# A change to a kernel

A Trainium2 kernel in raw Bass. Each change is traced through the code before it is run; then its result is given, and at the end why.

## The inputs

From the reference program:

~~~python
D_MODEL = 1024
BATCH = 1
SEQ = 512
DEPTH = 1
N_META = 16
ATT_HEADS = 4
ATT_HEAD_DIM = 64
ATT_V_DIM = 2 * ATT_HEAD_DIM
REC_HEADS = 4
REC_DK = 128
REC_DV = 128
ATT_WIDTH = ATT_HEADS * ATT_V_DIM
REC_WIDTH = REC_HEADS * REC_DV
MIX_WIDTH = ATT_WIDTH + REC_WIDTH
COL_SIZES = (
    ATT_HEADS * 2 * ATT_HEAD_DIM,
    ATT_HEADS * 2 * ATT_HEAD_DIM,
    ATT_WIDTH,
    REC_HEADS * REC_DK,
    REC_HEADS * REC_DK,
    REC_WIDTH,
    REC_WIDTH,
)
IN_COLS = sum(COL_SIZES)
SPLIT_POINTS = tuple(int(v) for v in np.cumsum(COL_SIZES)[:-1])
Q_BLOCK = 128
REC_CHUNK = 64
ROPE_THETA = 10000.0
PEER_HEADS = 8
PEER_QUERY_DIM = 256
N_KEYS = 128
N_EXPERTS = N_KEYS * N_KEYS
PEER_TOPK = 16
PEER_BLOCK = 128
EPS = 1e-6
CHUNK = 64
N_HEADS_SB = 8
HEAD_DIM_SB = 64
D_SB = N_HEADS_SB * HEAD_DIM_SB
N_GROUPS_SGU = 8
GROUP_DIM_SGU = 64
D_SGU = N_GROUPS_SGU * GROUP_DIM_SGU
SGU_CHUNK = 128
IN_WIDTHS = (D_SB, D_SB, D_SB, D_SB, D_SGU, D_SGU, D_SGU, D_MODEL, D_MODEL)
def setup_inputs(seed=0):
    out = dict(first_inputs(seed))
    for name, value in second_inputs(seed + 1).items():
        if name != "x":
            out[name + "_2"] = value
    return out
def setup_inputs(seed=0):
    import zlib
    import numpy as np
    out = dict(_drawn_inputs(seed))
    spreads = {}
    factors = {'rec_norm_w': 9.238,
     'diff_lambda_k2': 5.903,
     'diff_subln_w': 2.716,
     'sgu_ln_g_2': 3.324,
     'sgu_ln_b_2': 3.339,
     'b_spatial_2': 2.982,
     'diff_lambda_q1': 2.971,
     'ffn_norm_w': 3.597}
    for name, (base, spread) in spreads.items():
        noise = np.random.default_rng([zlib.crc32(name.encode()), seed]).standard_normal(out[name].shape)
        drawn = base * np.exp(spread * noise) if base else spread * noise
        out[name] = __import__('jax').numpy.asarray(drawn.astype(out[name].dtype))
    for name, factor in factors.items():
        out[name] = (out[name] * factor).astype(out[name].dtype)
    return out
~~~

## The kernel

This version passes the check below. Parts that the changes do not touch are left out, as marked.

~~~python
from contextlib import ExitStack
import numpy as np
import concourse.bass as bass
from concourse import mybir
ALU = mybir.AluOpType
ACT = mybir.ActivationFunctionType
AXX = mybir.AxisListType.X
F32 = mybir.dt.float32
U32 = mybir.dt.uint32
I32 = mybir.dt.int32
P = 128
D = 1024
KT = D // P
SEQ = 512
NB = SEQ // P
NM = 16
T = NM + SEQ
W = 512
HA, DH = 4, 64
HR = 4
LEVELS = 7
HP = 8
NK = 128
TOP = 16
SLOTS = HP * TOP
RING = 8
H2, DH2 = 8, 64
NG, GC = 8, 64
EPS = 1e-6
NEG = -1e30
FMIN = -3.4028234663852886e38
LAM0 = 0.2
RA = RB = 3
CHUNKS = ["ak", "av", "rf", "ri", "aq", "rq", "rg", "o0", "o1", "p0", "p1", "p2", "p3",
          "q2", "k2", "v2", "za", "ub", "vb", "zb", "ga0", "ga1", "gb0", "gb1", "up0", "up1", "w0", "w1"]
WIN_AT = {"aq": 0, "ak": 1, "av": 2, "rq": 3, "rf": 4, "ri": 5, "rg": 6}
WIN2_AT = {n: i for i, n in enumerate(["q2", "k2", "v2", "za", "ub", "vb", "zb", "ga0", "ga1", "gb0", "gb1"])}
JOBS_A = [("ak", 5), ("av", 5), ("rf", 5), ("ri", 5), ("aq", 4), ("rq", 4), ("rg", 4)]
JOBS_B = [("trA", 10), ("rotk", 5), ("rotq", 4)]
# ... lines 40 to 66 left out
def ends(jobs):
    at, out = 0, {}
    for name, n in jobs:
        at += n
        out[name] = at
    return out
A_END = ends(JOBS_A)
B_END = ends(JOBS_B)
class Arena:
    def __init__(self, tensor, at, end):
        self.tensor, self.at, self.end = tensor, at, end
    def take(self, n):
        ap = self.tensor[:, self.at:self.at + n]
        self.at += n
        assert self.at <= self.end, (self.at, self.end)
        return ap
def cut(ap, *dims):
    names = "abcd"[:len(dims)]
    return ap.rearrange(f"p ({' '.join(names)}) -> p {' '.join(names)}", **dict(zip(names, dims)))
def build(nc, t, out):
    ctx = ExitStack()
    with ctx:
        def sb(name, words, dt=F32):
            return ctx.enter_context(nc.sbuf_tensor(name, [P, words], dt))
        def sem(name):
            return ctx.enter_context(nc.semaphore(name))
        pa = [ctx.enter_context(nc.psum_tensor(f"pa{i}", [P, 512], F32)) for i in range(RA)]
        pb = [ctx.enter_context(nc.psum_tensor(f"pb{i}", [P, 512], F32)) for i in range(RB)]
        py = [ctx.enter_context(nc.psum_tensor(f"py{i}", [P, 512], F32)) for i in range(2)]
        ident = sb("ident", P)[:, :]
        h = cut(sb("h", NB * D)[:, :], NB, D)
        wbuf = cut(sb("wbuf", 2 * KT * W)[:, :], 2, KT, W)
        small = Arena(sb("small", 768), 0, 768)
        KB = 256
        area = sb("area", 39700)
# ... lines 102 to 148 left out
        AT = cut(p1.take(NB * W), NB, W)
        o_rec = cut(p1.take(NB * W), NB, W)
        S = p1.take(W)
# ... lines 152 to 160 left out
        wT = cut(p1.take(2 * 640), 2, 640)
        mixT = cut(area[:, word(_qr):word(_qr) + KT * SEQ], KT, SEQ)
        sq = S
        p2 = Arena(area, 0, 39700)
        xn = cut(p2.take(NB * D), NB, D)
        _xnt = p2.take(KT * SEQ)
        xnT = cut(_xnt, KT, SEQ)
        qp = cut(p2.take(4 * SEQ), 4, SEQ)
        skT = cut(p2.take(2 * HP * NK), 2 * HP, NK)
        tk = Arena(area, word(_xnt), word(_xnt) + 8192)
        sc = cut(p2.take(NB * 2 * HP * NK), NB, 2 * HP, NK)
        ur = cut(p2.take(RING * D), RING, D)
        vr_ = cut(p2.take(RING * D), RING, D)
        ffnw = p2.take(D)
        dg = cut(p2.take(RING * P), RING, P)
        hid = cut(tk.take(2 * SLOTS), 2, SLOTS)
        idxu = cut(tk.take(2 * SLOTS).bitcast(I32), 2, SLOTS)
        iru = cut(p2.take(2 * RING).bitcast(I32), 2, RING)
        irv = cut(p2.take(2 * RING).bitcast(I32), 2, RING)
        d8 = p2.take(RING)
        dots = tk.take(SLOTS)
        gate = cut(tk.take(2 * SLOTS), 2, SLOTS)
        sv = cut(tk.take(2 * HP * TOP), 2 * HP, TOP)
        si = cut(tk.take(2 * HP * TOP).bitcast(U32), 2 * HP, TOP)
        sif = cut(tk.take(2 * HP * TOP), 2 * HP, TOP)
        s2 = tk.take(NK)
        cand = cut(tk.take(HP * TOP * TOP), HP, TOP, TOP)
        c2 = tk.take(TOP * TOP)
        ts_ = cut(tk.take(HP * TOP), HP, TOP)
        pos = cut(tk.take(HP * TOP).bitcast(U32), HP, TOP)
        pi = cut(tk.take(HP * TOP).bitcast(U32), HP, TOP)
        pif = cut(tk.take(2 * HP * TOP), 2, HP * TOP)
        oh = tk.take(HP * TOP * TOP)
        e01 = cut(tk.take(2 * HP * TOP), 2, HP * TOP)
        gsum = tk.take(2 * HP)
        iota = small.take(TOP)
        finw1 = tk.take(D)
        zero = p2.take(P)
        p3 = Arena(area, 0, 39700)
        _ht = p3.take(KT * SEQ)
        hT = cut(_ht, KT, SEQ)
        o2 = cut(_ht[:, 0:NB * W], NB, W)
        _q2 = p3.take(2 * 4 * SEQ)
        q2T = cut(_q2[:, 0:2048], 4, SEQ)
        k2T = cut(_q2[:, 2048:4096], 4, SEQ)
        mT = cut(_q2, KT, SEQ)
        v2 = cut(p3.take(NB * W), NB, W)
# ... lines 208 to 237 left out
        a_full, a_free = sem("a_full"), sem("a_free")
        b_full, b_free = sem("b_full"), sem("b_free")
        act_s, dve_s = sem("act_s"), sem("dve_s")
        pool_s = sem("pool_s")
# ... lines 242 to 250 left out
        fv = sem("fv")
        u_free, v_free = sem("u_free"), sem("v_free")
        u_full = [sem(f"u_full{i}") for i in range(RING)]
        v_full = [sem(f"v_full{i}") for i in range(RING)]
        idx_ready, dots_ready, hid_ready = sem("idx_ready"), sem("dots_ready"), sem("hid_ready")
        gexp, gmax = sem("gexp"), sem("gmax")
        dg_ready = sem("dg_ready")
# ... lines 258 to 264 left out
        CP = 16 * 2
        CQ = 16 * 4
        @block.sync
        def _(sp):
# ... lines 269 to 275 left out
            for n, c in enumerate(CHUNKS):
                slot = wbuf[:, n % 2, :, :]
                if n >= 2:
                    last = CHUNKS[n - 2]
                    if last in A_END:
                        sp.wait_ge(a_full, A_END[last])
                    else:
                        sp.wait_ge(b_full, B_END[last])
# ... lines 284 to 301 left out
                if c == "p0":
                    sp.wait_ge(b_free, B_END["o1"])
                    sp.dma_start(skT, t["skT"]).then_inc(ld_p, 16)
                    sp.dma_start(ffnw, t["ffnw"].broadcast_to([P, D])).then_inc(ld_p, 16)
                if c == "k2":
                    sp.wait_ge(a_free, A_END["sc3"])
                    sp.dma_start(finw1, t["finw1"].broadcast_to([P, D])).then_inc(ld_p, 16)
                    sp.wait_ge(h1_done, 1)
                    sp.dma_start(lng, t["lng"].broadcast_to([P, W])).then_inc(ld_q, 16)
# ... lines 311 to 318 left out
        def _(pe):
            na, nb, nw, wl = [0], [0], [0], [0, 0]
            def a_bank():
                n = na[0]
                if n >= RA:
                    pe.wait_ge(a_free, n - RA + 1)
                na[0] += 1
                return pa[n % RA]
            def b_bank():
                n = nb[0]
                if n >= RB:
                    pe.wait_ge(b_free, n - RB + 1)
                nb[0] += 1
                return pb[n % RB]
            def chunk(n_dma=1):
                n = nw[0]
                wl[n % 2] += 16 * n_dma
                pe.wait_ge(w_in_sem[n % 2], wl[n % 2])
                nw[0] += 1
                return wbuf[:, n % 2, :, :]
            def at(name_a=None, name_b=None):
                if name_a:
                    assert na[0] == A_END[name_a], (name_a, na[0], A_END[name_a])
                if name_b:
                    assert nb[0] == B_END[name_b], (name_b, nb[0], B_END[name_b])
            def mm(o, l, r, start, stop):
                return nc.tensor.matmul(o, l, r, start=start, stop=stop, skip_group_check=True)
            def cols_real(w, src, lo, bank):
                for i in range(4):
                    ps = bank()
                    for k in range(KT):
                        last = mm(ps[:, 0:SEQ], w[:, k, P * i:P * (i + 1)], src[:, k, lo:lo + SEQ], k == 0, k == KT - 1)
                    last.then_inc(a_full, 1)
                return last
            def cols_meta(w):
                ps = a_bank()
                for i in range(4):
                    for k in range(KT):
                        last = mm(ps[:, NM * i:NM * (i + 1)], w[:, k, P * i:P * (i + 1)], aT[:, k, 0:NM],
                                  k == 0, k == KT - 1)
                last.then_inc(a_full, 1)
                return last
            def rows_real(w, src, lo):
                for b in range(NB):
                    ps = a_bank()
                    for k in range(KT):
                        last = mm(ps[:, :], src[:, k, lo + P * b:lo + P * (b + 1)], w[:, k, :], k == 0, k == KT - 1)
                    last.then_inc(a_full, 1)
            def rows_meta(w):
                ps = a_bank()
                for k in range(KT):
                    last = mm(ps[0:NM, :], aT[:, k, 0:NM], w[:, k, :], k == 0, k == KT - 1)
                last.then_inc(a_full, 1)
# ... lines 372 to 390 left out
            for i in range(HA):
                mm(b_bank()[:, 0:SEQ], rotm, raw[:, i, NM:T], True, True).then_inc(b_full, 1)
            ps = b_bank()
            for i in range(HA):
# ... lines 395 to 406 left out
            cols_real(w, aT, NM, a_bank)
            pe.wait_ge(a_free, A_END["aq"])
            for i in range(HA):
                mm(b_bank()[:, 0:SEQ], rotm, raw[:, i, NM:T], True, True).then_inc(b_full, 1)
            w = chunk()
            rows_real(w, aT, NM)
# ... lines 413 to 415 left out
            def scores(b, hh):
                lo = NM if b == NB - 1 else 0
                for part in range(2):
                    rows = slice(DH * part, DH * (part + 1))
                    mm(b_bank()[:, 0:NM + P * (b + 1) - lo], qT[rows, hh, P * b:P * (b + 1)],
                       kT[rows, hh, lo:NM + P * (b + 1)], True, True).then_inc(b_full, 1)
                for part in range(2 if lo else 0):
                    rows = slice(DH * part, DH * (part + 1))
                    mm(b_bank()[:, 0:NM], qT[rows, hh, P * b:P * (b + 1)], kT[rows, hh, 0:NM],
                       True, True).then_inc(b_full, 1)
            def sums(n, b, hh):
                pe.wait_ge(wt_ready, n + 1)
                ww = wts[:, n % 2, :]
                tiles = [ww[:, 0:P]] + [ww[:, NM + P * j:NM + P * (j + 1)] for j in range(b + 1)]
                for lo in range(0, len(tiles), 4):
# ... lines 431 to 433 left out
                    last.then_inc(a_full, 1)
                pe.wait_ge(a_free, A_END[f"wt{b}{hh}"])
                ps = a_bank()
                vcols = slice(P * hh, P * (hh + 1))
# ... lines 438 to 460 left out
            for b in [4] + list(range(NB)):
# ... lines 462 to 465 left out
                last.then_inc(a_full, 1)
            pe.wait_ge(a_free, A_END["kdt"])
            ps = b_bank()
            for hh in range(HR):
# ... lines 470 to 505 left out
            for b in range(NB):
                pe.wait_ge(xn_done, b + 1)
                for g in range(2):
# ... lines 509 to 512 left out
                    last.then_inc(a_full, 1)
            pe.wait_ge(a_free, A_END["xnt"])
            pe.wait_ge(ld_p, CP)
            for i in range(4):
                w = chunk()
                cols_real(w, xnT, 0, a_bank)
                pe.wait_ge(a_free, A_END[f"p{i}"])
                for b in range(NB):
                    ps = a_bank()
                    for j in range(4):
                        last = mm(ps[:, P * j:P * (j + 1)], qp[:, j, P * b:P * (b + 1)], skT[:, 4 * i + j, :], True, True)
                    last.then_inc(a_full, 1)
                at(f"sc{i}")
            for b in range(NB):
                if b:
                    pe.wait_ge(y_free, b)
                for c in range(2):
                    mm(py[c][:, :], ident, h[:, b, W * c:W * (c + 1)], True, False)
                with pe.Fori(0, SLOTS // RING) as it:
                    for s in range(RING):
                        if s % 4 == 0:
                            pe.wait_ge(dg_ready, it * 2 + (b * (SLOTS // 4) + s // 4 + 1))
                        pe.wait_ge(v_full[s], it * 16 + (b * (SLOTS // RING) * 16 + 16))
                        for c in range(2):
                            last = nc.tensor.matmul(py[c][:, :], dg[:, s, :], vr_[:, s, W * c:W * (c + 1)],
                                                    start=False, stop=False, skip_group_check=True)
                        last.then_inc(v_free, 1)
                for c in range(2):
                    last = mm(py[c][:, :], zero, h[:, b, W * c:W * (c + 1)], False, True)
                last.then_inc(y_full, 1)
            for b in range(NB):
                pe.wait_ge(rows_done, 5 + b + 1)
                for g in range(2):
                    ps = b_bank()
                    for k in range(4):
                        last = nc.tensor.transpose(ps[:, P * k:P * (k + 1)],
# ... lines 549 to 559 left out
            def scores2(b, hh):
                rows = slice(DH2 * (hh % 2), DH2 * (hh % 2 + 1))
                mm(b_bank()[:, 0:P * (b + 1)], q2T[rows, hh // 2, P * b:P * (b + 1)], k2T[rows, hh // 2, 0:P * (b + 1)],
                   True, True).then_inc(b_full, 1)
            scores2(*pairs2[0])
            for n, (b, hh) in enumerate(pairs2):
# ... lines 566 to 571 left out
                last.then_inc(a_full, 1)
                pe.wait_ge(a_free, A_END[f"w2{b}{hh}"])
                ps = a_bank()
                for j in range(b + 1):
# ... lines 576 to 593 left out
            at("yt")
            pe.wait_ge(a_free, A_END["yt"])
            for j in range(2):
                w = chunk(2)
# ... lines 598 to 613 left out
            at("mt")
            pe.wait_ge(a_free, A_END["mt"])
            for j in range(2):
                w = chunk()
# ... lines 618 to 624 left out
        def _(act):
            na, own = [0], [0]
            fn = nc.scalar.activation
            def bank():
                act.wait_ge(a_full, na[0] + 1)
                na[0] += 1
                return pa[(na[0] - 1) % RA]
            def step(ins):
                own[0] += 1
                ins.then_inc(act_s, 1)
                act.wait_ge(act_s, own[0])
            def empty(dst, func=ACT.Copy, cols=slice(0, 512), rows=slice(0, P), scale=1.0, view=None):
                ps = bank()[rows, cols]
                if view:
                    ps = view(ps)
                fn(dst, ps, func, scale=scale).then_inc(a_free, 1)
            act.wait_ge(ld_x, 32)
            act.wait_ge(dve_s, 1)
            for b in range(NB):
                fn(an[:, b, :], h[:, b, :], ACT.Square, accum_out=ss[:, b:b + 1])
# ... lines 645 to 695 left out
            for l in range(LEVELS):
# ... lines 697 to 699 left out
                fn(e3[:, :, half:], e3[:, :, half:], ACT.Exp)
                fn(e3[:, :, 0:half], e3[:, :, 0:half], ACT.Exp, scale=-1.0).then_inc(ex_done, 1)
            act.wait_ge(d_done, LEVELS + 1)
            fn(ex, ex, ACT.Exp)
# ... lines 704 to 717 left out
            act.wait_ge(ms_done, 4)
            fn(rt[:, 0:NB], ss[:, 0:NB], ACT.Sqrt).then_inc(rt_done, 1)
            for b in range(NB):
                for g in range(2):
                    empty(xnT[:, 4 * g:4 * g + 4, P * b:P * (b + 1)], view=lambda x: cut(x, 4, P))
            for i in range(4):
                for j in range(4):
                    empty(qp[:, j, :])
                for b in range(NB):
                    empty(sc[:, b, 4 * i:4 * i + 4, :], view=lambda x: cut(x, 4, P))
            for b in range(NB + 1):
                if b < NB:
                    act.wait_ge(gmax, b + 1)
                    fn(gate[:, b % 2, :], gate[:, b % 2, :], ACT.Exp).then_inc(gexp, 1)
                if b < NB:
                    act.wait_ge(dots_ready, b + 1)
                    fn(dots, dots, ACT.Gelu).then_inc(hid_ready, 1)
            act.wait_ge(y_free, NB)
            for b in range(NB):
                last = fn(xn[:, b, :], h[:, b, :], ACT.Square, accum_out=ss[:, b:b + 1])
            last.then_inc(sq_done, 1)
            act.wait_ge(ms_done, 5)
            fn(rt[:, 0:NB], ss[:, 0:NB], ACT.Sqrt).then_inc(rt_done, 1)
            act.wait_ge(h1_done, 1)
            for b in range(NB):
                last = fn(an2[:, b, :], h[:, b, :], ACT.Square, accum_out=ss[:, b:b + 1])
# ... lines 744 to 792 left out
        def _(dve):
            nb_, own = [0], [0]
            V = nc.vector
            def bank():
                dve.wait_ge(b_full, nb_[0] + 1)
                nb_[0] += 1
                return pb[(nb_[0] - 1) % RB]
            def emptied(ins):
                ins.then_inc(b_free, 1)
                dve.wait_ge(b_free, nb_[0])
            def step(ins):
                own[0] += 1
                ins.then_inc(dve_s, 1)
                dve.wait_ge(dve_s, own[0])
            def mean_root(k, n, count):
                V.tensor_scalar(ss[:, 0:n], ss[:, 0:n], 1.0 / count, EPS, ALU.mult, ALU.add).then_inc(ms_done, 1)
                dve.wait_ge(rt_done, k)
                V.reciprocal(rs[:, 0:n], rt[:, 0:n]).then_inc(rs_done, 1)
                dve.wait_ge(rs_done, k)
            def copy_level(l):
                for b in range(NB):
                    emptied(V.copy_predicated(cut(AT[:, b, :], HR, P),
                                              masks[:, l, :].bitcast(I32).unsqueeze(1).broadcast_to([P, HR, P]),
                                              cut(bank()[:, :], HR, P)))
# ... lines 817 to 825 left out
            step(V.reduce_sum(lamt[:, 0:1], lam_in[:, 0, :], AXX))
            V.reduce_sum(lamt[:, 1:2], lam_in[:, 2, :], AXX).then_inc(prm_d, 1)
            V.memset(kmt, 0.0)
            V.memset(S, 0.0)
# ... lines 830 to 837 left out
            for b in [4] + list(range(NB)):
                n = NM if b == 4 else P
                lo = 0 if b == 4 else NM + P * b
                for g in range(2):
                    ps = cut(bank()[:, :], 4, P)[:, :, 0:n]
                    emptied(V.tensor_tensor(aT[:, 4 * g:4 * g + 4, lo:lo + n], ps,
                                    normw[:, 4 * g:4 * g + 4].unsqueeze(2).broadcast_to([P, 4, n]), ALU.mult))
            dve.wait_ge(a_free, A_END["ak"])
            step(V.tensor_tensor(kT, raw, cosT.unsqueeze(1).broadcast_to([P, HA, T]), ALU.mult))
            for i in range(HA):
# ... lines 848 to 853 left out
            emptied(V.tensor_tensor(kT[:, :, 0:NM], kT[:, :, 0:NM], cut(St[:, 0:HA * NM], HA, NM), ALU.add))
            dve.wait_ge(a_free, A_END["rf"])
            for i in range(HR):
                for x in (_kr[:, SEQ * i:SEQ * (i + 1)], kmt[:, NM * i:NM * (i + 1)]):
# ... lines 858 to 870 left out
            step(last)
            dve.wait_ge(a_free, A_END["aq"])
            step(V.tensor_tensor(qT, raw[:, :, NM:T], cosT[:, NM:T].unsqueeze(1).broadcast_to([P, HA, SEQ]), ALU.mult))
            for i in range(HA):
# ... lines 875 to 878 left out
            for b in range(NB):
                nk = NM + P * (b + 1)
                dl = NM + P * b
                for hh in range(HA):
# ... lines 883 to 891 left out
                    step(V.tensor_reduce(mx[:, 0, :], es[:, :, 0:nk], AXX, ALU.max))
                    V.tensor_scalar(nm[:, 0, :], mx[:, 0, :], -(DH ** -0.5), None, ALU.mult).then_inc(mx_done, 1)
                    dve.wait_ge(e_done, n + 1)
                    step(V.reciprocal(rr[:, 0, :], rsum[:, 0, :]))
                    step(V.tensor_scalar(rr[:, 0, 1:2], rr[:, 0, 1:2], lam, -1.0, ALU.mult, ALU.mult))
                    if n >= 2:
                        dve.wait_ge(a_free, A_END[f"wt{(n - 2) // HA}{(n - 2) % HA}"])
                    step(V.tensor_scalar(es[:, 0, 0:nk], es[:, 0, 0:nk], rr[:, 0, 0:1], None, ALU.mult))
                    V.scalar_tensor_tensor(wts[:, n % 2, 0:nk], es[:, 1, 0:nk], rr[:, 0, 1:2], es[:, 0, 0:nk],
                                           ALU.mult, ALU.add).then_inc(wt_ready, 1)
                    n += 1
            for l in range(LEVELS):
# ... lines 904 to 917 left out
                V.tensor_tensor(x3[:, :, half:], e3[:, :, half:], q3[:, :, half:], ALU.mult)
                V.tensor_tensor(x3[:, :, 0:half], e3[:, :, 0:half], k3[:, :, 0:half], ALU.mult).then_inc(x_ready, 1)
            for l in (LEVELS - 1, LEVELS):
                copy_level(l)
# ... lines 922 to 925 left out
            V.tensor_tensor(ex.rearrange("p (n s) -> p n s", s=P), c3[:, :, P - 1:P].broadcast_to([P, HR * NB, P]), c3,
                            ALU.subtract).then_inc(d_done, 1)
            dve.wait_ge(ex_done, LEVELS + 1)
            V.tensor_tensor(_qr, _qr, x0, ALU.mult)
# ... lines 930 to 935 left out
            for b in range(NB - 1):
                ps = bank()
                dve.wait_ge(a_full, A_END[f"ro{b}"])
                elb = el[:, 0:16].rearrange("p (h b) -> p h b", b=NB)[:, :, b:b + 1].broadcast_to([P, HR, P])
                step(V.tensor_tensor(cut(S, HR, P), cut(S, HR, P), elb, ALU.mult))
# ... lines 941 to 943 left out
            for k, (rows, end) in enumerate(((o_att, "o33"), (o_rec, "ro3"))):
                dve.wait_ge(a_free, A_END[end])
                flat = (o_att, o_rec)[k].rearrange("p b n -> p (b n)")
                step(V.tensor_tensor(cum, flat, flat, ALU.mult))
# ... lines 948 to 964 left out
                for b in range(NB):
                    emptied(V.tensor_tensor(h[:, b, W * j:W * (j + 1)], h[:, b, W * j:W * (j + 1)], bank()[:, :], ALU.add))
            dve.wait_ge(sq_done, 2)
            mean_root(4, NB, D)
            dve.wait_ge(ld_p, CP)
            for b in range(NB):
                V.scalar_tensor_tensor(xn[:, b, :], h[:, b, :], rs[:, b:b + 1], ffnw, ALU.mult, ALU.mult)\
                    .then_inc(xn_done, 1)
            dve.wait_ge(xn_done, NB)
            dve.wait_ge(a_free, A_END["sc3"])
            def topk(b):
                for i in range(2 * HP):
                    row = sc[:, b, i, :]
                    step(V.max(sv[:, i, 0:8], row))
                    V.max_index(si[:, i, 0:8], sv[:, i, 0:8], row)
                    step(V.match_replace(s2, sv[:, i, 0:8], row, FMIN))
                    step(V.max(sv[:, i, 8:16], s2))
                    step(V.max_index(si[:, i, 8:16], sv[:, i, 8:16], s2))
                step(V.tensor_copy(sif, si))
                sv2 = sv.rearrange("p (h a) k -> p h a k", a=2)
                sf2 = sif.rearrange("p (h a) k -> p h a k", a=2)
                dims = [P, HP, TOP, TOP]
                step(V.tensor_tensor(cand, sv2[:, :, 0, :].unsqueeze(3).broadcast_to(dims),
                                     sv2[:, :, 1, :].unsqueeze(2).broadcast_to(dims), ALU.add))
                for i in range(HP):
                    row = cand[:, i, :, :].rearrange("p a b -> p (a b)")
                    step(V.max(ts_[:, i, 0:8], row))
                    V.max_index(pos[:, i, 0:8], ts_[:, i, 0:8], row)
                    step(V.match_replace(c2, ts_[:, i, 0:8], row, FMIN))
                    step(V.max(ts_[:, i, 8:16], c2))
                    step(V.max_index(pos[:, i, 8:16], ts_[:, i, 8:16], c2))
                g3 = cut(gate[:, b % 2, :], HP, TOP)
                V.tensor_tensor(g3, ts_, ts_[:, :, 0:1].broadcast_to([P, HP, TOP]), ALU.subtract).then_inc(gmax, 1)
                for a in range(2):
                    if a == 0:
                        step(V.tensor_scalar(pi, pos, 4, None, ALU.logical_shift_right))
                    else:
                        step(V.tensor_scalar(pi, pos, TOP - 1, None, ALU.bitwise_and))
                    step(V.tensor_copy(cut(pif[:, a, :], HP, TOP), pi))
                    o4 = cut(oh, HP, TOP, TOP)
                    step(V.tensor_tensor(cut(oh, SLOTS, TOP), pif[:, a, :].unsqueeze(2).broadcast_to([P, SLOTS, TOP]),
                                         iota.unsqueeze(1).broadcast_to([P, SLOTS, TOP]), ALU.is_equal))
                    step(V.tensor_tensor(o4, o4, sf2[:, :, a, :].unsqueeze(2).broadcast_to(dims), ALU.mult))
                    step(V.tensor_reduce(e01[:, a, :], cut(oh, SLOTS, TOP), AXX, ALU.add))
                V.scalar_tensor_tensor(idxu[:, b % 2, :], e01[:, 0, :], float(NK), e01[:, 1, :], ALU.mult, ALU.add)\
                    .then_inc(idx_ready, 1)
                dve.wait_ge(gexp, b + 1)
                step(V.tensor_reduce(gsum[:, 0:HP], g3, AXX, ALU.add))
                step(V.reciprocal(gsum[:, HP:2 * HP], gsum[:, 0:HP]))
                step(V.tensor_tensor(g3, g3, gsum[:, HP:2 * HP].unsqueeze(2).broadcast_to([P, HP, TOP]), ALU.mult))
            V.memset(zero, 0.0).then_inc(v_free, RING)
            V.memset(d8, 0.0).then_inc(u_free, RING)
            dve.wait_ge(u_free, RING)
            for stage in range(NB + 1):
                if stage < NB:
                    topk(stage)
                bb, bv = stage, stage - 1
                with dve.Fori(0, SLOTS // RING) as it:
                    if stage < NB:
                        for s in range(RING):
                            dve.wait_ge(u_full[s], it * 16 + (bb * (SLOTS // RING) * 16 + 16))
                            V.tensor_tensor_reduce(ur[:, s, :], ur[:, s, :], xn[:, bb, :], 1.0, 0.0, ALU.mult, ALU.add,
                                                   d8[:, s:s + 1]).then_inc(u_free, 1)
                        dve.wait_ge(u_free, it * RING + (RING + bb * SLOTS + RING))
                        V.tensor_copy(dots[:, bass.ds(it * RING, RING)], d8).then_inc(fv, 1)
                        dve.wait_ge(fv, it + (bb * (SLOTS // RING) + 1))
                    if stage:
                        for half in range(2):
                            dve.wait_ge(v_free, it * RING + (bv * SLOTS + 4 * half + 4))
                            V.tensor_tensor(dg[:, 4 * half:4 * half + 4, :], ident.unsqueeze(1).broadcast_to([P, 4, P]),
                                            hid[:, bv % 2, bass.ds(it * RING + 4 * half, 4)].unsqueeze(2)
                                            .broadcast_to([P, 4, P]), ALU.mult).then_inc(dg_ready, 1)
                if stage < NB:
                    dve.wait_ge(fv, (bb + 1) * (SLOTS // RING))
                    V.memset(d8, 0.0).then_inc(dots_ready, 1)
                    dve.wait_ge(hid_ready, bb + 1)
                    step(V.tensor_tensor(hid[:, bb % 2, :], dots, gate[:, bb % 2, :], ALU.mult))
                if stage:
                    dve.wait_ge(y_full, stage)
                    for c in range(2):
                        last = V.tensor_copy(h[:, bv, W * c:W * (c + 1)], py[c][:, :])
                    last.then_inc(y_free, 1)
            dve.wait_ge(sq_done, 3)
            mean_root(5, NB, D)
            dve.wait_ge(ld_p, CP + 16)
            for b in range(NB):
                last = V.scalar_tensor_tensor(h[:, b, :], h[:, b, :], rs[:, b:b + 1], finw1, ALU.mult, ALU.mult)
# ... lines 1052 to 1059 left out
            dve.wait_ge(ld_q, CQ)
            dve.wait_ge(a_free, A_END["vb"])
            vflat = vb.rearrange("p b n -> p (b n)")
            NGB = NB * NG
# ... lines 1064 to 1075 left out
            step(V.tensor_tensor(cut(vc, NB, W), cut(vc, NB, W), lng.unsqueeze(1).broadcast_to([P, NB, W]), ALU.mult))
            V.tensor_tensor(vb, cut(vc, NB, W), lnb.unsqueeze(1).broadcast_to([P, NB, W]), ALU.add).then_inc(ln_v, 1)
            step(V.memset(ones, 1.0))
            n = 0
            for b in range(NB):
                nk = P * (b + 1)
                for hh in range(H2):
# ... lines 1083 to 1093 left out
                    step(V.tensor_tensor_scan(rcs[:, 0:nk][:, ::-1], ones[:, 0:nk], rc[:, ::-1], 0.0, ALU.mult, ALU.add))
                    V.tensor_tensor(z[:, 0:nk], z[:, 0:nk], rcs[:, 0:nk], ALU.subtract).then_inc(wl_ready, 1)
                    n += 1
            dve.wait_ge(a_free, A_END["o237"])
            for b in range(NB):
                ps = bank()
# ... lines 1100 to 1121 left out
        def _(pool):
            steps = 0
            for stage in range(NB + 1):
                bu, bv = stage, stage - 1
                if stage < NB:
                    pool.wait_ge(idx_ready, stage + 1)
                per = (stage < NB) + (stage > 0)
                with pool.Fori(0, SLOTS // (2 * RING)) as it:
                    for turn in range(2):
                        at = it * (2 * RING) + turn * RING
                        if stage < NB:
                            nc.gpsimd.tensor_copy(iru[:, turn, :], idxu[:, bu % 2, bass.ds(at, RING)]).then_inc(pool_s, 1)
                        if stage:
                            nc.gpsimd.tensor_copy(irv[:, turn, :], idxu[:, bv % 2, bass.ds(at, RING)]).then_inc(pool_s, 1)
                        pool.wait_ge(pool_s, it * (2 * per) + (steps + per * (turn + 1)))
                        nc.gpsimd.nop(nofuse=True)
                        for s in range(RING):
                            if stage < NB:
                                pool.wait_ge(u_free, it * (2 * RING) + (bu * SLOTS + turn * RING + s + 1))
                                nc.gpsimd.nop(nofuse=True)
                                nc.gpsimd.indirect_dma_start(ur[:, s, :], None, t["peer_u"], bass.IndirectOffsetOnAxis(
                                    ap=iru[:, turn, s:s + 1].bitcast(U32), axis=0)).then_inc(u_full[s], 16)
                            if stage:
                                pool.wait_ge(v_free, it * (2 * RING) + (bv * SLOTS + turn * RING + s + 1))
                                nc.gpsimd.nop(nofuse=True)
                                nc.gpsimd.indirect_dma_start(vr_[:, s, :], None, t["peer_v"], bass.IndirectOffsetOnAxis(
                                    ap=irv[:, turn, s:s + 1].bitcast(U32), axis=0)).then_inc(v_full[s], 16)
                steps += (SLOTS // RING) * per
def word(ap):
    return ap.offset
def shape_constants():
# ... lines 1153 to 1158 left out
    half = DH // 2
# ... lines 1160 to 1177 left out
def kernel(**inputs):
# ... lines 1179 to 1202 left out
    for name, a in arrays.items():
        a = c(a)
        feed[f"in_{name}"] = a
        t[name] = nc.dram_tensor(f"in_{name}", a.shape, mybir.dt.from_np(a.dtype), kind="ExternalInput").ap()
    out = nc.dram_tensor("out_0", (SEQ, D), F32, kind="ExternalOutput").ap()
# ... lines 1208 to 1211 left out
~~~

## The check

Each version is built for the chip and then run in the instruction-level simulator with its race detector on. The run must end, and the outputs must be finite and agree with the reference within bounds. A version can fail by a data race, a semaphore race, a deadlock, NaN or inf, wrong values, a read of memory that it has not written, or a refusal by the build. The simulator fills memory that was never written with NaN and refuses most reads of bytes that still belong to an earlier tile.

## Change 1, to the kernel above

~~~diff
--- before.py
+++ after.py
@@ -18,12 +18,14 @@
 W = 512
 HA, DH = 4, 64
 HR = 4
+HEAD_STEPS = 24
 LEVELS = 7
 HP = 8
 NK = 128
 TOP = 16
 SLOTS = HP * TOP
 RING = 8
+ROUNDS = SLOTS // RING
 H2, DH2 = 8, 64
 NG, GC = 8, 64
 EPS = 1e-6
@@ -167,35 +169,37 @@
         xnT = cut(_xnt, KT, SEQ)
         qp = cut(p2.take(4 * SEQ), 4, SEQ)
         skT = cut(p2.take(2 * HP * NK), 2 * HP, NK)
-        tk = Arena(area, word(_xnt), word(_xnt) + 8192)
-        sc = cut(p2.take(NB * 2 * HP * NK), NB, 2 * HP, NK)
+        sc = cut(p2.take(NB * 2 * HP * NK), NB, 2 * HP * NK)
         ur = cut(p2.take(RING * D), RING, D)
         vr_ = cut(p2.take(RING * D), RING, D)
-        ffnw = p2.take(D)
-        dg = cut(p2.take(RING * P), RING, P)
-        hid = cut(tk.take(2 * SLOTS), 2, SLOTS)
-        idxu = cut(tk.take(2 * SLOTS).bitcast(I32), 2, SLOTS)
+        _ffn = p2.take(D)
+        ffnw = _ffn
+        dg = cut(_xnt[:, 0:2 * RING * P], 2, RING, P)
+        finw1 = _xnt[:, 2 * RING * P:2 * RING * P + D]
+        hid = cut(p2.take(2 * SLOTS), 2, SLOTS)
+        idxu = cut(p2.take(3 * SLOTS).bitcast(I32), 3, SLOTS)
+        gate = cut(p2.take(2 * SLOTS), 2, SLOTS)
+        dots = p2.take(SLOTS)
         iru = cut(p2.take(2 * RING).bitcast(I32), 2, RING)
         irv = cut(p2.take(2 * RING).bitcast(I32), 2, RING)
         d8 = p2.take(RING)
-        dots = tk.take(SLOTS)
-        gate = cut(tk.take(2 * SLOTS), 2, SLOTS)
-        sv = cut(tk.take(2 * HP * TOP), 2 * HP, TOP)
-        si = cut(tk.take(2 * HP * TOP).bitcast(U32), 2 * HP, TOP)
-        sif = cut(tk.take(2 * HP * TOP), 2 * HP, TOP)
+        gsum = p2.take(2 * HP)
+        zero = p2.take(P)
+        mark = p2.take(2)
+        iota = small.take(TOP)
+        tk = Arena(area, word(_ffn), word(_ffn) + D)
+        rows2 = cut(tk.take(2 * NK), 2, NK)
         s2 = tk.take(NK)
-        cand = cut(tk.take(HP * TOP * TOP), HP, TOP, TOP)
-        c2 = tk.take(TOP * TOP)
-        ts_ = cut(tk.take(HP * TOP), HP, TOP)
-        pos = cut(tk.take(HP * TOP).bitcast(U32), HP, TOP)
-        pi = cut(tk.take(HP * TOP).bitcast(U32), HP, TOP)
-        pif = cut(tk.take(2 * HP * TOP), 2, HP * TOP)
-        oh = tk.take(HP * TOP * TOP)
-        e01 = cut(tk.take(2 * HP * TOP), 2, HP * TOP)
-        gsum = tk.take(2 * HP)
-        iota = small.take(TOP)
-        finw1 = tk.take(D)
-        zero = p2.take(P)
+        sv = cut(tk.take(2 * TOP), 2, TOP)
+        si = cut(tk.take(2 * TOP).bitcast(U32), 2, TOP)
+        sif = cut(tk.take(2 * TOP), 2, TOP)
+        cand = tk.take(TOP * TOP)
+        top_s = tk.take(TOP)
+        pos = tk.take(TOP).bitcast(U32)
+        pi = tk.take(TOP).bitcast(U32)
+        e01 = cut(tk.take(2 * TOP), 2, TOP)
+        c2 = rows2.rearrange("p a k -> p (a k)")
+        oh = cut(c2, TOP, TOP)
         p3 = Arena(area, 0, 39700)
         _ht = p3.take(KT * SEQ)
         hT = cut(_ht, KT, SEQ)
@@ -528,15 +532,15 @@
                     pe.wait_ge(y_free, b)
                 for c in range(2):
                     mm(py[c][:, :], ident, h[:, b, W * c:W * (c + 1)], True, False)
-                with pe.Fori(0, SLOTS // RING) as it:
-                    for s in range(RING):
-                        if s % 4 == 0:
-                            pe.wait_ge(dg_ready, it * 2 + (b * (SLOTS // 4) + s // 4 + 1))
-                        pe.wait_ge(v_full[s], it * 16 + (b * (SLOTS // RING) * 16 + 16))
-                        for c in range(2):
-                            last = nc.tensor.matmul(py[c][:, :], dg[:, s, :], vr_[:, s, W * c:W * (c + 1)],
-                                                    start=False, stop=False, skip_group_check=True)
-                        last.then_inc(v_free, 1)
+                with pe.Fori(0, ROUNDS // 2) as it:
+                    for turn in range(2):
+                        pe.wait_ge(dg_ready, it * 2 + (b * ROUNDS + turn + 1))
+                        for s in range(RING):
+                            pe.wait_ge(v_full[s], it * 32 + (b * ROUNDS * 16 + 16 * turn + 16))
+                            for c in range(2):
+                                last = nc.tensor.matmul(py[c][:, :], dg[:, turn, s, :], vr_[:, s, W * c:W * (c + 1)],
+                                                        start=False, stop=False, skip_group_check=True)
+                            last.then_inc(v_free, 1)
                 for c in range(2):
                     last = mm(py[c][:, :], zero, h[:, b, W * c:W * (c + 1)], False, True)
                 last.then_inc(y_full, 1)
@@ -724,14 +728,14 @@
                 for j in range(4):
                     empty(qp[:, j, :])
                 for b in range(NB):
-                    empty(sc[:, b, 4 * i:4 * i + 4, :], view=lambda x: cut(x, 4, P))
+                    empty(sc[:, b, W * i:W * (i + 1)])
             for b in range(NB + 1):
+                if b:
+                    act.wait_ge(dots_ready, b)
+                    fn(dots, dots, ACT.Gelu).then_inc(hid_ready, 1)
                 if b < NB:
                     act.wait_ge(gmax, b + 1)
                     fn(gate[:, b % 2, :], gate[:, b % 2, :], ACT.Exp).then_inc(gexp, 1)
-                if b < NB:
-                    act.wait_ge(dots_ready, b + 1)
-                    fn(dots, dots, ACT.Gelu).then_inc(hid_ready, 1)
             act.wait_ge(y_free, NB)
             for b in range(NB):
                 last = fn(xn[:, b, :], h[:, b, :], ACT.Square, accum_out=ss[:, b:b + 1])
@@ -800,10 +804,14 @@
             def emptied(ins):
                 ins.then_inc(b_free, 1)
                 dve.wait_ge(b_free, nb_[0])
-            def step(ins):
+            def step(ins, it=None):
                 own[0] += 1
                 ins.then_inc(dve_s, 1)
-                dve.wait_ge(dve_s, own[0])
+                if it is None:
+                    dve.wait_ge(dve_s, own[0])
+                else:
+                    dve.wait_ge(dve_s, it * HEAD_STEPS + own[0])
+                    V.nop(nofuse=True)
             def mean_root(k, n, count):
                 V.tensor_scalar(ss[:, 0:n], ss[:, 0:n], 1.0 / count, EPS, ALU.mult, ALU.add).then_inc(ms_done, 1)
                 dve.wait_ge(rt_done, k)
@@ -971,74 +979,93 @@
                 V.scalar_tensor_tensor(xn[:, b, :], h[:, b, :], rs[:, b:b + 1], ffnw, ALU.mult, ALU.mult)\
                     .then_inc(xn_done, 1)
             dve.wait_ge(xn_done, NB)
-            dve.wait_ge(a_free, A_END["sc3"])
-            def topk(b):
-                for i in range(2 * HP):
-                    row = sc[:, b, i, :]
-                    step(V.max(sv[:, i, 0:8], row))
-                    V.max_index(si[:, i, 0:8], sv[:, i, 0:8], row)
-                    step(V.match_replace(s2, sv[:, i, 0:8], row, FMIN))
-                    step(V.max(sv[:, i, 8:16], s2))
-                    step(V.max_index(si[:, i, 8:16], sv[:, i, 8:16], s2))
-                step(V.tensor_copy(sif, si))
-                sv2 = sv.rearrange("p (h a) k -> p h a k", a=2)
-                sf2 = sif.rearrange("p (h a) k -> p h a k", a=2)
-                dims = [P, HP, TOP, TOP]
-                step(V.tensor_tensor(cand, sv2[:, :, 0, :].unsqueeze(3).broadcast_to(dims),
-                                     sv2[:, :, 1, :].unsqueeze(2).broadcast_to(dims), ALU.add))
-                for i in range(HP):
-                    row = cand[:, i, :, :].rearrange("p a b -> p (a b)")
-                    step(V.max(ts_[:, i, 0:8], row))
-                    V.max_index(pos[:, i, 0:8], ts_[:, i, 0:8], row)
-                    step(V.match_replace(c2, ts_[:, i, 0:8], row, FMIN))
-                    step(V.max(ts_[:, i, 8:16], c2))
-                    step(V.max_index(pos[:, i, 8:16], ts_[:, i, 8:16], c2))
-                g3 = cut(gate[:, b % 2, :], HP, TOP)
-                V.tensor_tensor(g3, ts_, ts_[:, :, 0:1].broadcast_to([P, HP, TOP]), ALU.subtract).then_inc(gmax, 1)
+            def best_keys(b, it, first, a):
+                if a == 0:
+                    step(V.tensor_copy(rows2.rearrange("p a k -> p (a k)"),
+                                       sc[:, b, bass.ds(it * (2 * NK) + first * 2 * NK, 2 * NK)]), it)
+                step(V.max(sv[:, a, 0:8], rows2[:, a, :]), it)
+                V.max_index(si[:, a, 0:8], sv[:, a, 0:8], rows2[:, a, :])
+                step(V.match_replace(s2, sv[:, a, 0:8], rows2[:, a, :], FMIN), it)
+                step(V.max(sv[:, a, 8:16], s2), it)
+                step(V.max_index(si[:, a, 8:16], sv[:, a, 8:16], s2), it)
+            def best_sums(b, it, first):
+                V.tensor_copy(sif, si)
+                step(V.tensor_tensor(cut(cand, TOP, TOP), sv[:, 0, :].unsqueeze(2).broadcast_to([P, TOP, TOP]),
+                                     sv[:, 1, :].unsqueeze(1).broadcast_to([P, TOP, TOP]), ALU.add), it)
+                step(V.max(top_s[:, 0:8], cand), it)
+                V.max_index(pos[:, 0:8], top_s[:, 0:8], cand)
+                step(V.match_replace(c2, top_s[:, 0:8], cand, FMIN), it)
+                step(V.max(top_s[:, 8:16], c2), it)
+                step(V.max_index(pos[:, 8:16], top_s[:, 8:16], c2), it)
+                step(V.tensor_scalar(gate[:, b % 2, bass.ds(it * TOP + first * TOP, TOP)], top_s, top_s[:, 0:1], None,
+                                     ALU.subtract), it)
+            def experts(b, it, first):
                 for a in range(2):
                     if a == 0:
-                        step(V.tensor_scalar(pi, pos, 4, None, ALU.logical_shift_right))
+                        step(V.tensor_scalar(pi, pos, 4, None, ALU.logical_shift_right), it)
                     else:
-                        step(V.tensor_scalar(pi, pos, TOP - 1, None, ALU.bitwise_and))
-                    step(V.tensor_copy(cut(pif[:, a, :], HP, TOP), pi))
-                    o4 = cut(oh, HP, TOP, TOP)
-                    step(V.tensor_tensor(cut(oh, SLOTS, TOP), pif[:, a, :].unsqueeze(2).broadcast_to([P, SLOTS, TOP]),
-                                         iota.unsqueeze(1).broadcast_to([P, SLOTS, TOP]), ALU.is_equal))
-                    step(V.tensor_tensor(o4, o4, sf2[:, :, a, :].unsqueeze(2).broadcast_to(dims), ALU.mult))
-                    step(V.tensor_reduce(e01[:, a, :], cut(oh, SLOTS, TOP), AXX, ALU.add))
-                V.scalar_tensor_tensor(idxu[:, b % 2, :], e01[:, 0, :], float(NK), e01[:, 1, :], ALU.mult, ALU.add)\
-                    .then_inc(idx_ready, 1)
+                        step(V.tensor_scalar(pi, pos, TOP - 1, None, ALU.bitwise_and), it)
+                    step(V.tensor_tensor(oh, pi.unsqueeze(2).broadcast_to([P, TOP, TOP]),
+                                         iota.unsqueeze(1).broadcast_to([P, TOP, TOP]), ALU.is_equal), it)
+                    step(V.tensor_tensor(oh, oh, sif[:, a, :].unsqueeze(1).broadcast_to([P, TOP, TOP]), ALU.mult), it)
+                    step(V.tensor_reduce(e01[:, a, :], oh, AXX, ALU.add), it)
+                step(V.scalar_tensor_tensor(idxu[:, b % 3, bass.ds(it * TOP + first * TOP, TOP)], e01[:, 0, :],
+                                            float(NK), e01[:, 1, :], ALU.mult, ALU.add), it)
+            def gates(b):
+                V.tensor_copy(mark[:, 1:2], gate[:, b % 2, 0:1]).then_inc(gmax, 1)
                 dve.wait_ge(gexp, b + 1)
+                g3 = cut(gate[:, b % 2, :], HP, TOP)
                 step(V.tensor_reduce(gsum[:, 0:HP], g3, AXX, ALU.add))
                 step(V.reciprocal(gsum[:, HP:2 * HP], gsum[:, 0:HP]))
                 step(V.tensor_tensor(g3, g3, gsum[:, HP:2 * HP].unsqueeze(2).broadcast_to([P, HP, TOP]), ALU.mult))
+            for i in range(4):
+                dve.wait_ge(a_free, A_END[f"sc{i}"])
+                base = own[0]
+                with dve.Fori(0, 2) as it:
+                    best_keys(0, it, 2 * i, 0)
+                    best_keys(0, it, 2 * i, 1)
+                    best_sums(0, it, 2 * i)
+                    experts(0, it, 2 * i)
+                assert own[0] - base == HEAD_STEPS, own[0] - base
+                own[0] += HEAD_STEPS
+            V.tensor_copy(mark[:, 0:1], gate[:, 0, 0:1]).then_inc(idx_ready, 1)
+            gates(0)
             V.memset(zero, 0.0).then_inc(v_free, RING)
             V.memset(d8, 0.0).then_inc(u_free, RING)
             dve.wait_ge(u_free, RING)
             for stage in range(NB + 1):
-                if stage < NB:
-                    topk(stage)
                 bb, bv = stage, stage - 1
-                with dve.Fori(0, SLOTS // RING) as it:
-                    if stage < NB:
-                        for s in range(RING):
-                            dve.wait_ge(u_full[s], it * 16 + (bb * (SLOTS // RING) * 16 + 16))
+                with dve.Fori(0, ROUNDS // 2) as it:
+                    for turn in range(2):
+                        if stage:
+                            dve.wait_ge(v_free, it * (2 * RING) + (bv * SLOTS + turn * RING))
+                            V.tensor_tensor(dg[:, turn, :, :], ident.unsqueeze(1).broadcast_to([P, RING, P]),
+                                            hid[:, bv % 2, bass.ds(it * (2 * RING) + turn * RING, RING)].unsqueeze(2)
+                                            .broadcast_to([P, RING, P]), ALU.mult).then_inc(dg_ready, 1)
+                        for s in range(RING if stage < NB else 0):
+                            dve.wait_ge(u_full[s], it * 32 + (bb * ROUNDS * 16 + 16 * turn + 16))
                             V.tensor_tensor_reduce(ur[:, s, :], ur[:, s, :], xn[:, bb, :], 1.0, 0.0, ALU.mult, ALU.add,
                                                    d8[:, s:s + 1]).then_inc(u_free, 1)
-                        dve.wait_ge(u_free, it * RING + (RING + bb * SLOTS + RING))
-                        V.tensor_copy(dots[:, bass.ds(it * RING, RING)], d8).then_inc(fv, 1)
-                        dve.wait_ge(fv, it + (bb * (SLOTS // RING) + 1))
-                    if stage:
-                        for half in range(2):
-                            dve.wait_ge(v_free, it * RING + (bv * SLOTS + 4 * half + 4))
-                            V.tensor_tensor(dg[:, 4 * half:4 * half + 4, :], ident.unsqueeze(1).broadcast_to([P, 4, P]),
-                                            hid[:, bv % 2, bass.ds(it * RING + 4 * half, 4)].unsqueeze(2)
-                                            .broadcast_to([P, 4, P]), ALU.mult).then_inc(dg_ready, 1)
+                            if stage < NB - 1 and s % 4 == 3:
+                                if turn == 0:
+                                    best_keys(bb + 1, it, 0, s // 4)
+                                elif s == 3:
+                                    best_sums(bb + 1, it, 0)
+                                else:
+                                    experts(bb + 1, it, 0)
+                        if stage < NB:
+                            dve.wait_ge(u_free, it * (2 * RING) + (RING + bb * SLOTS + (turn + 1) * RING))
+                            V.tensor_copy(dots[:, bass.ds(it * (2 * RING) + turn * RING, RING)], d8).then_inc(fv, 1)
+                            dve.wait_ge(fv, it * 2 + (bb * ROUNDS + turn + 1))
+                if stage < NB - 1:
+                    own[0] += HEAD_STEPS * (ROUNDS // 2 - 1)
+                    V.tensor_copy(mark[:, 0:1], gate[:, (bb + 1) % 2, 0:1]).then_inc(idx_ready, 1)
                 if stage < NB:
-                    dve.wait_ge(fv, (bb + 1) * (SLOTS // RING))
                     V.memset(d8, 0.0).then_inc(dots_ready, 1)
                     dve.wait_ge(hid_ready, bb + 1)
                     step(V.tensor_tensor(hid[:, bb % 2, :], dots, gate[:, bb % 2, :], ALU.mult))
+                if stage < NB - 1:
+                    gates(bb + 1)
                 if stage:
                     dve.wait_ge(y_full, stage)
                     for c in range(2):
@@ -1130,9 +1157,9 @@
                     for turn in range(2):
                         at = it * (2 * RING) + turn * RING
                         if stage < NB:
-                            nc.gpsimd.tensor_copy(iru[:, turn, :], idxu[:, bu % 2, bass.ds(at, RING)]).then_inc(pool_s, 1)
+                            nc.gpsimd.tensor_copy(iru[:, turn, :], idxu[:, bu % 3, bass.ds(at, RING)]).then_inc(pool_s, 1)
                         if stage:
-                            nc.gpsimd.tensor_copy(irv[:, turn, :], idxu[:, bv % 2, bass.ds(at, RING)]).then_inc(pool_s, 1)
+                            nc.gpsimd.tensor_copy(irv[:, turn, :], idxu[:, bv % 3, bass.ds(at, RING)]).then_inc(pool_s, 1)
                         pool.wait_ge(pool_s, it * (2 * per) + (steps + per * (turn + 1)))
                         nc.gpsimd.nop(nofuse=True)
                         for s in range(RING):
~~~

### Trace

1. Hunks in order.
- Constants `HEAD_STEPS = 24`, `ROUNDS = 16`.
- Layout: `sc` flat; `dg` is 2×RING×P in `_xnt[0:2048]`; `finw1` in `_xnt[2048:3072]`; `hid`, `idxu` (3 deep), `gate`, `dots`, `gsum`, `zero`, `mark` in `p2`; `tk` overlays `ffnw`; `c2`, `oh` alias `rows2`.
- PE loop: 8 trips × 2 turns, waits on `dg_ready`, `v_full`.
- ACT: flat `sc`; Gelu of block b-1 before Exp of block b.
- `step(ins, it)`: register wait plus `nop`.
- DVE: per-head top-k in `Fori`; `mark` copies carry `idx_ready`, `gmax`.
- Pool: `idxu` index `% 3`.

2. Space. `p2` words: xn 4096, xnt 4096, qp 2048, skT 2048, sc 8192, ur 8192, vr 8192, ffn 1024 = 37888; plus 256+384+256+128+16+16+8+16+128+2 = 1210; total 39098 ≤ 39700. `tk`: 256+128+32·3+256+16·3+32 = 816 ≤ 1024. `area` keeps its size.

3. Step count. `best_keys` a=0: 5, a=1: 4; `best_sums`: 1+1+1+1+1+1 = 6; `experts`: 4·2+1 = 9. Sum 24, so the assert holds. First loop: trip 1 waits `24+own`; then `own += 24` gives base+48, the real count. Main loop: 24 traced plus 24·7 = 192 = 8 trips. Trace order in the body (turn 0 s=3, s=7, turn 1 s=3, s=7) is keys 0, keys 1, sums, experts, matching execution.

4. Overlay `tk` on `ffnw`. The readers of `ffnw` are the four `scalar_tensor_tensor`; `dve.wait_ge(xn_done, NB)` precedes the first `rows2` write. Closed by that wait.

5. `dg`, `finw1` over `xnT`. PE's last `xnT` read is chunk p3. DVE waits `a_free ≥ A_END["sc3"]` at i=3, before any `dg` write; SP waits the same count before loading `finw1`. The ranges 0:2048 and 2048:3072 are disjoint. `sc[:, 0, it*256 + 2i*256]` spans 512i..512i+511, written by job `sc{i}`, which the wait at i covers.

6. Same-engine hazards in the head code. `V.max_index(si[:, a, 0:8], ...)` has no increment but is followed by stepped instructions, as is `V.tensor_copy(sif, si)`, whose `si` input was stepped and whose reader in `experts` comes several steps later. `match_replace(c2, ...)` overwrites `rows2` after stepped reads; `oh` is written after `step(max_index(pos[:, 8:16], ..., c2))`. Next trip's copy into `rows2` follows the stepped `tensor_reduce` of `oh`. The `mark` copies read `gate`, stepped in `best_sums`. The two writes of `mark[:, 0:1]` are separated by steps. `dots`: the removed `wait_ge(fv, ...)` is repeated by the loop's last wait, it=7, turn=1: 14+16bb+2 = 16(bb+1).

7. Does the `dg` wait protect the slot? `v_free` starts at 8 (the memset), and PE adds 1 per slot. For global round r = 16bv+2it+turn the wait is `v_free ≥ 8r`. `dg[:, turn]` was last read in round r-2; after it completes the value is 8+8(r-1) = 8r. So for r ≥ 2 the count is exact: r=2 waits 16 (round 0 done), r=63 waits 504 (rounds 0..61 done: 8+496). PE waits `dg_ready ≥ r+1`, `v_full[s] ≥ 16(r+1)`: it·32+256b+16·turn+16 agrees. Pool waits `v_free ≥ 8r+s+1`, meaning slot s of round r-1 is done.

8. The first rounds of that wait. r=0: `wait_ge(v_free, 0)`, met at once. r=1: `wait_ge(v_free, 8)`, met by the memset of stage setup, a DVE increment by 8 that finished before `wait_ge(u_free, RING)` on the later memset; ScalarE/VectorE queues are strict FIFO per the Trainium skill, "PSUM — Partial Sum Buffer". Can a PE increment be the one to meet it? PE increments need `dg_ready`, issued after the memset's increment, so 8 is reached only by the memset. The old code's first waits (4, 8) were met the same way.

9. `zero` ordering to PE: memset, then `dg_ready` later on DVE, which PE waits on before the closing matmul. `zero` lies in `p2` at about word 38968; earlier-phase users of those bytes are done before `xn` is formed, through `h`. The move from 38936 stays in the same region.

10. `u_free`. Start 8; round r adds 8; the wait is 16it+8+128bb+8(turn+1) = 8+8(r+1). Exact. `d8` rewrite follows the `fv` wait. The `memset(d8)` ending a stage is followed by `step(hid)` before the next accumulate.

11. `idxu` depth. In DVE stage k, `idxu[(k+1)%3]` is written while Pool reads k%3 and (k-1)%3. Slot (k+1)%3 last held block k-2, read by Pool in its stage k-1 for `irv`. First reuse: k=2, slot 0, read in Pool stage 1. The first write is after `u_full` waits of block 2, whose DMAs Pool issues in stage 2 after its `pool_s` waits of stage 1. Ordered. Pool waits `idx_ready ≥ stage+1`: increments are 1 at setup plus stages 0..2, total 4.

12. `gate` depth 2. In stage bb, `gate[(bb+1)%2]` is written; the previous contents (block bb-1) were read by the stepped `hid` multiply of stage bb-1, and ACT's Exp on it was awaited in `gates`. `hid[bb%2]` is written after the loop that reads `hid[bv%2]`; its older readers are `dg` writes of stage bb-1, followed by steps.

13. ACT/DVE order. ACT empties all `sc` first, then b=0: Exp after `gmax ≥ 1`; b=1: Gelu after `dots_ready ≥ 1`, Exp after `gmax ≥ 2`. DVE: `gates(0)`, stage 0 `dots_ready`, `hid_ready ≥ 1`, `gates(1)`. Same sequence through b=4 (Gelu only).

14. Deadlock across DVE, PE, Pool in stage 1. Round j: DVE needs PE round j-2 and u gathers of round j. Pool at round j, slot s, needs `u_free` of round j-1 and PE's round j-1 slot s; PE round j-1 needs `dg` j-1, written before DVE's round j-1 dots. No cycle. At a block boundary, stage 2 round 0 needs `v_free ≥ 128`, already reached; PE needs `y_free ≥ 1`, given at the end of DVE stage 1 after `y_full`, which needs only block 0's `dg` and gathers. Pool stage 2 needs `idx_ready ≥ 3`, given before that. Last stage: the body has only `dg` writes, each turn separated through the PE wait.

15. Values and operands. Heads: `first=2i`, it 0..1 give heads 0..7; gate and idx offsets 16·head. `tensor_tensor(oh, pi(U32), iota(F32), is_equal)` mixes types; the Trainium skill, "VectorE: DVE Perf Modes", states integer operands are converted to fp32, exact below 2^24, and values are 0..15. The I32 output at a register offset is in SBUF. The cand layout a·16+b matches shift and mask. Whether the builder runs out of registers for the many `it*24+own` waits, the Trainium skill does not say; each wait is followed by a `nop`, as in the Pool loop.

16. Weighing. No certain fault emerged. The riskiest new access is the `dg[:, turn]` rewrite, closed by `dve.wait_ge(v_free, it * (2 * RING) + (bv * SLOTS + turn * RING))`; next is `idxu % 3`, closed through `u_full`. Residual risk: a build refusal over registers or mixed types, or a flagged race on the unstepped copies. The forecast is a pass.

Verdict before the run: it passes the check (chance of passing: 62 in 100).

### Result

The version passed the check.

## Why change 1 passed

A near version failed with a data race:

~~~text
RaceCondition: Single-core race (core 0)
WRITE(area) without proper synchronization with prior op WRITE(area) which is DVE instruction #576, but this WRITE is only synchronized with DVE instructions through #575.
Prior Instruction I-5140 : DVE TensorCopy out=[dt.float32@area_set+38952:[[39700, 128], [1, 1]]] in=[dt.float32@area_set+38528:[[39700, 128], [1, 1]]]  update:S[idx_ready]++1
Current Instruction I-5141 : DVE TensorCopy out=[dt.float32@area_set+38952:[[39700, 128], [1, 1]]] in=[dt.float32@area_set+38528:[[39700, 128], [1, 1]]]  update:S[gmax]++1
~~~

From that version to this one:

~~~diff
--- before.py
+++ after.py
@@ -186,4 +186,5 @@
         gsum = p2.take(2 * HP)
         zero = p2.take(P)
+        mark = p2.take(2)
         iota = small.take(TOP)
         tk = Arena(area, word(_ffn), word(_ffn) + D)
@@ -1012,5 +1013,5 @@
                                             float(NK), e01[:, 1, :], ALU.mult, ALU.add), it)
             def gates(b):
-                V.tensor_copy(gsum[:, 0:1], gate[:, b % 2, 0:1]).then_inc(gmax, 1)
+                V.tensor_copy(mark[:, 1:2], gate[:, b % 2, 0:1]).then_inc(gmax, 1)
                 dve.wait_ge(gexp, b + 1)
                 g3 = cut(gate[:, b % 2, :], HP, TOP)
@@ -1028,5 +1029,5 @@
                 assert own[0] - base == HEAD_STEPS, own[0] - base
                 own[0] += HEAD_STEPS
-            V.tensor_copy(gsum[:, 0:1], gate[:, 0, 0:1]).then_inc(idx_ready, 1)
+            V.tensor_copy(mark[:, 0:1], gate[:, 0, 0:1]).then_inc(idx_ready, 1)
             gates(0)
             V.memset(zero, 0.0).then_inc(v_free, RING)
@@ -1059,5 +1060,5 @@
                 if stage < NB - 1:
                     own[0] += HEAD_STEPS * (ROUNDS // 2 - 1)
-                    V.tensor_copy(gsum[:, 0:1], gate[:, (bb + 1) % 2, 0:1]).then_inc(idx_ready, 1)
+                    V.tensor_copy(mark[:, 0:1], gate[:, (bb + 1) % 2, 0:1]).then_inc(idx_ready, 1)
                 if stage < NB:
                     V.memset(d8, 0.0).then_inc(dots_ready, 1)
~~~

The fragile places are the marker copies that carry `idx_ready` and `gmax` out of the new `Fori` loops. After the four head loops, `V.tensor_copy(mark[:, 0:1], gate[:, 0, 0:1]).then_inc(idx_ready, 1)` is followed at once by `gates(0)`, whose first instruction is `V.tensor_copy(mark[:, 1:2], gate[:, b % 2, 0:1]).then_inc(gmax, 1)`. No wait stands between them. They are safe because `mark = p2.take(2)` gives each its own word.

In the near version both wrote `gsum[:, 0:1]`. The message names this pair: I-5140 (`idx_ready`) and I-5141 (`gmax`) both write `area_set+38952`, the offset of `gsum` (37888+256+384+256+128+16+16+8), and read `gate` at 38528. The second is synchronized only through #575, while the first is #576.

The rule comes from the message: two VectorE writes to the same bytes need a wait or an explicit drain between them, even on one engine's queue. The Trainium skill, "VectorE: DVE Perf Modes", measures a same-engine hazard for read-after-write only. Both copies stored the same value, so harm on the chip is unlikely (not run).

Repeated writes to one word are covered too. Later writes of `mark[:, 0:1]` follow `step` waits, as do later writes of `mark[:, 1:2]`. In the stage loop, `step(V.tensor_tensor(hid[:, bb % 2, :], ...))` separates the `idx_ready` copy from `gates(bb + 1)`.

The trace in hindsight. One number is plainly false: step 9 has `zero` move from 38936, but the old takes put it at 38952 (37888+1024+16+16+8); nothing rests on that number. Steps 3, 7 and 11 decided it; their counts recompute. Step 6 checked repeated writes of `mark[:, 0:1]` but never set the `idx_ready` copy beside its neighbour in `gates(0)`, the unwaited pair that separate words make safe; step 16 ranked `dg` riskiest instead. Step 6 undercounts: `mark[:, 0:1]` is written four times, from two sites. Step 9 rested on left-out lines for earlier users of `zero`'s bytes. The pass settles, for build and simulator only, the doubts on registers, the mixed-type `is_equal` and the unstepped copies.

To carry over. When a dummy copy is added only to carry a semaphore increment, check the bytes it writes against the instructions next to it on the same engine: two such writes to one word with no wait between them are flagged as a race.
